# A change to a kernel

A Trainium2 kernel in raw Bass. Each change is traced through the code before it is run; then its result is given, and at the end why.

## The inputs

From the reference program:

~~~python
D_MODEL = 1024
BATCH = 1
SEQ = 256
DEPTH = 1
CHUNK = 64
Q_BLOCK = 128
EPS = 1e-6
D_ATTN = D_MODEL // 2
HEAD_DIM = 64
N_HEADS = D_ATTN // HEAD_DIM
N_IDX_HEADS = 4
IDX_DIM = 64
TOPK_MAX = 256
D_POOL = D_MODEL // 2
POOL_WINDOWS = (2, 4, 8, 16)
N_POOL_GROUPS = len(POOL_WINDOWS)
POOL_GROUP_DIM = D_POOL // N_POOL_GROUPS
N_BRANCH = 2
N_EXPERTS = 32
TOP_K_EXPERTS = 4
D_EXPERT = D_MODEL
SWIGLU_LIMIT = 7.0
SWIGLU_ALPHA = 1.702
_WIDTHS = (D_ATTN, D_ATTN, D_ATTN, N_IDX_HEADS * IDX_DIM, IDX_DIM, N_IDX_HEADS, D_POOL, N_BRANCH * D_MODEL)
D_IN_PROJ = sum(_WIDTHS)
SPLIT_OFFSETS = tuple(int(v) for v in np.cumsum(_WIDTHS)[:-1])
kernel_name = "hybrid_dsa_pool_moe_block"
_drawn_inputs = setup_inputs
def setup_inputs(seed: int = 0) -> dict:
    key = jax.random.key(seed)
    ks = jax.random.split(key, 20)
    f32 = jnp.float32
    nrm = lambda k, shape, s: jax.random.normal(k, shape, f32) * s
    return {
        "x": nrm(ks[0], (BATCH, SEQ, D_MODEL), 1.0),
        "attn_norm_g": 1.0 + nrm(ks[1], (DEPTH, D_MODEL), 0.05),
        "w_in": nrm(ks[2], (DEPTH, D_MODEL, D_IN_PROJ), D_MODEL ** -0.5),
        "q_norm_g": 1.0 + nrm(ks[3], (DEPTH, HEAD_DIM), 0.05),
        "k_norm_g": 1.0 + nrm(ks[4], (DEPTH, HEAD_DIM), 0.05),
        "pool_w": nrm(ks[5], (DEPTH, N_POOL_GROUPS, POOL_GROUP_DIM, POOL_GROUP_DIM), POOL_GROUP_DIM ** -0.5),
        "pool_b": nrm(ks[6], (DEPTH, D_POOL), 0.02),
        "pool_scale": 1.0 + nrm(ks[7], (DEPTH, D_POOL), 0.05),
        "w_branch_attn": nrm(ks[8], (DEPTH, D_ATTN, D_MODEL), D_ATTN ** -0.5),
        "w_branch_pool": nrm(ks[9], (DEPTH, D_POOL, D_MODEL), D_POOL ** -0.5),
        "w_out": nrm(ks[10], (DEPTH, D_MODEL, D_MODEL), D_MODEL ** -0.5),
        "ffn_norm_g": 1.0 + nrm(ks[11], (DEPTH, D_MODEL), 0.05),
        "router_w": nrm(ks[12], (DEPTH, D_MODEL, N_EXPERTS), D_MODEL ** -0.5),
        "router_b": nrm(ks[13], (DEPTH, N_EXPERTS), 0.01),
        "expert_w1": nrm(ks[14], (DEPTH, N_EXPERTS, D_MODEL, 2 * D_EXPERT), D_MODEL ** -0.5),
        "expert_b1": nrm(ks[15], (DEPTH, N_EXPERTS, 2 * D_EXPERT), 0.02),
        "expert_w2": nrm(ks[16], (DEPTH, N_EXPERTS, D_EXPERT, D_MODEL), D_EXPERT ** -0.5),
        "expert_b2": nrm(ks[17], (DEPTH, N_EXPERTS, D_MODEL), 0.02),
    }
def setup_inputs(seed=0):
    import zlib
    import numpy as np
    out = dict(_drawn_inputs(seed))
    spreads = {}
    factors = {'q_norm_g': 4.13, 'k_norm_g': 3.072, 'expert_b1': 5.503, 'expert_b2': 6.362}
    for name, (base, spread) in spreads.items():
        noise = np.random.default_rng([zlib.crc32(name.encode()), seed]).standard_normal(out[name].shape)
        drawn = base * np.exp(spread * noise) if base else spread * noise
        out[name] = __import__('jax').numpy.asarray(drawn.astype(out[name].dtype))
    for name, factor in factors.items():
        out[name] = (out[name] * factor).astype(out[name].dtype)
    return out
~~~

## The kernel

This version passes the check below. Parts that the changes do not touch are left out, as marked.

~~~python
from contextlib import ExitStack
import concourse.bass as bass
# ... lines 3 to 9 stand in the diff
P = 128
BANK = 512
EPS = 1e-6
CHUNK = 64
TOPK_MAX = 256
POOL_WINDOWS = (2, 4, 8, 16)
SWIGLU_LIMIT = 7.0
SWIGLU_ALPHA = 1.702
TOP_EXPERTS = 4
NOT_SELECTED = -1.0e30
INADMISSIBLE = -1.0e38
TAKEN = -3.0e38
SLOTS = 64
FIRST_SLOTS = 64
def block_kernel(nc, x, attn_norm_g, w_in, q_norm_g, k_norm_g, pool_w, pool_b, pool_scale,
                 w_branch_attn, w_branch_pool, w_out, ffn_norm_g, router_w, router_b,
                 expert_w1, expert_b1, expert_w2, expert_b2, out):
    _, T, D = x.shape
    HD = q_norm_g.shape[1]
    DA = w_branch_attn.shape[1]
    H = DA // HD
    G = len(POOL_WINDOWS)
    E = router_w.shape[2]
    FE = expert_w2.shape[2]
    IH, ID = 4, 64
    TT = T // P
    KD = D // P
    KA = DA // P
    TOPK = min(TOPK_MAX, T // 4)
    KEYS = [P * (tt + 1) for tt in range(TT)]
    KEY_AT = [0, KEYS[0]]
    KEYS_ALL = sum(KEYS)
    COL_IQ = 3 * DA
    COL_IK = COL_IQ + IH * ID
    COL_IW = COL_IK + ID
    COL_U = COL_IW + IH
    COL_G = COL_U + DA
    W_IDX = COL_U - COL_IQ
    assert T == 2 * P and D == 1024 and DA == BANK and HD == 64 and FE == D and E == 32
    assert P % CHUNK == 0 and 2 * CHUNK == P and TOPK == CHUNK
    (B_IDX, B_K, B_Q, B_V, B_U, B_G0) = range(6)
    B_WA, B_WP, B_WO = B_G0 + 4, B_G0 + 5, B_G0 + 6
    N_BLOCKS = B_WO + 2
    POSITIONS = 6
    RING = 10
    CHUNK_N = 4096
    W1_ROWS, W2_ROWS = CHUNK_N // (2 * FE), CHUNK_N // D
    W1_CHUNKS, W2_CHUNKS = KD // W1_ROWS, KD // W2_ROWS
    CHUNKS = E * (W1_CHUNKS + W2_CHUNKS)
    SLOT_ORDER = (1, 9, 2, 3, 4, 6, 7, 8, 5, 0)
    with ExitStack() as ctx:
        def sb(name, shape, dt=F32):
            return ctx.enter_context(nc.sbuf_tensor(name, shape, dt))
        def sem(name):
            return ctx.enter_context(nc.semaphore(name))
        ring = sb("ring", [P, RING, CHUNK_N])
# ... lines 66 to 86 left out
        xs = sb("xs", [P, TT, D])
        xn = sb("xn", [P, TT, D])
        work = sb("work", [P, 8, BANK])
# ... lines 90 to 92 left out
        uT = xn[:, 0, :].rearrange("p (g t) -> p g t", g=G)
        sumT = xn[:, 1, :].rearrange("p (g t) -> p g t", g=G)
        mergedT = [xn[:, tt, :].rearrange("p (k t) -> p k t", k=KD) for tt in range(TT)]
        x1T = work[:, 1:5].rearrange("p a (b t) -> p a b t", b=4)
# ... lines 97 to 103 stand in the diff
        bias_pick = sb("bias_pick", [P, SLOTS])
        mod_e = sb("mod_e", [P, E])
        b1_rows = sb("b1_rows", [P, BANK])
        ident = sb("ident", [P, P])
# ... lines 108 to 115 stand in the diff
        gain_rows = sb("gain_rows", [8, P])
        vec_rows = sb("vec_rows", [10, P])
        vecs = sb("vecs", [P, 26])
        V_G1, V_PB, V_PS, V_QK, V_G2 = 0, 8, 12, 16, 18
        pool_wsb = sb("pool_wsb", [P, G, P])
        inv_count = sb("inv_count", [P, G, 16])
        top8 = sb("top8", [P, TT, 8])
        stats = sb("stats", [P, 2, 4 * TT])
        head_ss = sb("head_ss", [P, 2 * TT, H])
        eps = sb("eps", [P, 1])
        neg_max = sb("neg_max", [P, TT, H])
        iw = sb("iw", [P, TT, IH])
        max_l = sb("max_l", [P, TT, H])
        den = sb("den", [P, TT, H])
# ... lines 130 to 143 stand in the diff
        bank = [ctx.enter_context(nc.psum_tensor(f"bank{i}", [P, BANK], F32)) for i in range(8)]
        acc = bank[0:4]
        ps_gate, ps_lin, ps_out, ps_gather = bank[4:8]
        x_in = [sem(f"x_in{i}") for i in range(TT)]
        small_in = sem("small_in")
# ... lines 149 to 155 stand in the diff
            gate_ps gate_sb probT_ps probT_sb attn_ps attn_ok attnT_ps attnT_sb diff_ok
            pooled_ps pooled_sb branch_ps merge_ok mergedT_ps mergedT_sb out_ps x1_ok x1_rms
            x1T_ps x1T_act x1T_dve rw_ok logits2_ps rt_top rt_exp rt_ok weight_ok logits2_read weightT_ps weightT_sb first_pick place_ps
            place_ok most_ok result_dve result_act stored bias_ok""".split()
        s = {n: sem(n) for n in names}
# ... lines 161 to 168 stand in the diff
        block = ctx.enter_context(nc.Block())
        class Chain:
            def __init__(self, eng, step):
                self.eng, self.step, self.n = eng, step, 0
            def link(self, ins):
                self.n += 1
                ins.then_inc(self.step, 1)
                self.eng.wait_ge(self.step, self.n)
        def at_block(i):
            return ring[:, i % POSITIONS, :]
        def block_w(i, width, rows=KD):
# ... lines 180 to 190 left out
        PROB_AT = {u: BANK * j + P * i for j, job in enumerate(PROB_JOBS) for i, u in enumerate(job)}
# ... lines 192 to 194 left out
        def w2_chunk(e, c):
            return (e + 1) * (W1_CHUNKS + W2_CHUNKS) + (W1_CHUNKS - W2_CHUNKS if e < E - 1 else -W2_CHUNKS) + c
        W1_LAST = [w1_chunk(e, W1_CHUNKS - 1) for e in range(E)]
        W2_LAST = [w2_chunk(e, W2_CHUNKS - 1) for e in range(E)]
        def chunk_slot(n):
            return ring[:, SLOT_ORDER[n % RING], :]
        def chunk_landed(n):
            return chunk_in[n % RING], 16 * (n // RING + 1)
# ... lines 203 to 205 left out
        def w2_dram(e, c):
            rows = W2_ROWS * P
            return expert_w2[0][bass.ds(e, 1), c * rows:(c + 1) * rows, :].rearrange("a (p k) n -> p (a k n)", p=P)
        def every(ap, step, j):
            at = j // step * step * P
            return ap[:, at:at + step * P].rearrange("p (n k) -> p k n", k=step)[:, j % step, :]
# ... lines 212 to 218 left out
        def gather_first(pe, tt):
            for k in range(KD):
                at = (k % 4) * P + (k // 4) * SLOTS
                mm = pe.matmul(ps_gather[:, at:at + SLOTS], every(xn[:, tt, :], W1_ROWS, k), pick[:, tt, :],
                               start=(tt == 0 and k == 0), stop=(tt == TT - 1), skip_group_check=True)
            return mm
        def transpose_rows(pe):
# ... lines 226 to 234 stand in the diff
                dst = (ps_gate, ps_lin)[q // 2][SLOTS * (q % 2):SLOTS * (q % 2 + 1), :]
                rows = slice(E * q, E * (q + 1))
                mm = pe.matmul(dst, bias_pick[rows, :], b1_rows[rows, :], start=first, stop=not first, skip_group_check=True)
            return mm
        def up(pe, w, c, bias_first=True):
            for a in range(W1_ROWS):
                k = c * W1_ROWS + a
                at = (k % 4) * P + (k // 4) * SLOTS
                for q in range(4):
                    dst = (ps_gate, ps_lin)[q // 2][SLOTS * (q % 2):SLOTS * (q % 2 + 1), :]
                    col = a * 2 * FE + q * BANK
                    mm = pe.matmul(dst, hTe[:, at:at + SLOTS], w[:, col:col + BANK],
                                   start=(k == 0 and not bias_first), stop=(k == KD - 1 and bias_first), skip_group_check=True)
            return mm
# ... lines 249 to 252 left out
        def down(pe, w, c, rows=range(W2_ROWS)):
            for a in rows:
                k = c * W2_ROWS + a
                at = (k % 4) * P + (k // 4) * SLOTS
                for half in range(2):
                    col = a * D + half * BANK
                    mm = pe.matmul(ps_out[SLOTS * half:SLOTS * (half + 1), :], actT_e[:, at:at + SLOTS],
                                   w[:, col:col + BANK], start=(k == 0), stop=(k == KD - 1))
            return mm
        def scatter(pe, done=None):
            for tt in range(TT):
                for half in range(2):
                    rows = halves(half)
                    mm = pe.matmul(acc[2 * tt + half][:, :], putT[rows, tt * P:(tt + 1) * P], out_e[rows, :],
                                   start=False, stop=True, skip_group_check=True)
                    if done is not None:
                        mm.then_inc(done, 1)
            return mm
        def build_pick(ids, e):
            for tt in range(TT):
                last = nc.vector.tensor_scalar(pick[:, tt, :], ids[:, 0:SLOTS], place[:, tt, bass.ds(e, 1)], None, ALU.is_equal)
            return last
        def build_put(ids, e):
            for tt in range(TT):
                last = nc.vector.tensor_scalar(put[:, tt, :], ids[:, :], place[:, tt, bass.ds(e, 1)],
                                               weight[:, tt, bass.ds(e, 1)], ALU.is_equal, ALU.mult)
            return last
        def build_bias_pick(e):
            return nc.vector.tensor_copy(bias_pick[:, :], mod_e[:, bass.ds(e, 1)].to_broadcast([P, SLOTS]))
# ... lines 282 to 288 left out
        def _(sp):
            for tt in range(TT):
                sp.dma_start(xs[:, tt, :], x[0, tt * P:(tt + 1) * P, :]).then_inc(x_in[tt], 16)
            def used(i):
                done, n = {B_IDX: (s["idx_ps"], 2), B_K: (s["k_ps"], TT), B_Q: (s["q_ps"], TT), B_V: (s["v_ps"], TT),
                           B_U: (s["uT_ps"], 2), B_WA: (s["branch_ps"], 2 * TT), B_WP: (s["branch_ps"], 2 * TT),
                           B_WO: (s["out_ps"], 2 * TT)}.get(i, (s["gate_ps"], TT * (i - B_G0 + 1)))
                sp.wait_ge(done, n)
            def load_block(i):
                if i == B_IDX:
                    dst, src = block_w(i, W_IDX), w_in[0][:, COL_IQ:COL_U]
                elif i < B_WA:
                    col = {B_K: DA, B_Q: 0, B_V: 2 * DA, B_U: COL_U}.get(i, COL_G + (i - B_G0) * BANK)
                    dst, src = block_w(i, BANK), w_in[0][:, col:col + BANK]
                elif i == B_WA:
                    dst, src = block_w(i, D, KA), w_branch_attn[0]
                elif i == B_WP:
                    dst, src = block_w(i, D, KA), w_branch_pool[0]
                else:
                    half = i - B_WO
                    dst, src = block_w(i, D, KD // 2), w_out[0][half * D // 2:(half + 1) * D // 2, :]
# ... lines 310 to 343 left out
            for e in range(1, E):
                if e < E - 1:
                    for c in range(W1_CHUNKS):
                        slot_free(w1_chunk(e + 1, c) - RING)
                        load_w1(e + 1, c)
                for c in range(W2_CHUNKS):
                    slot_free(w2_chunk(e, c) - RING)
# ... lines 351 to 360 stand in the diff
                with sp.Fori(0, PASSES) as r:
                    with sp.Fori(0, E) as e:
                        sp.wait_ge(acc_done, (r * E + e) * (2 * TT) + 2 * TT)
                        for c in range(W1_CHUNKS):
                            sp.dma_start(ring[:, c, :], w1_dram(e, c)).then_inc(f_w, 16)
                        for c in range(W2_CHUNKS):
                            sp.dma_start(ring[:, W1_CHUNKS + c, :], w2_dram(e, c)).then_inc(f_w, 16)
            for j in range(2 * TT):
                tt, cols = j // 2, slice((j % 2) * BANK, (j % 2 + 1) * BANK)
# ... lines 370 to 373 left out
        def _(pool):
            chain = Chain(pool, pool_step)
            chain.link(nc.gpsimd.memset(ident[:, :], 0.0))
            nc.gpsimd.affine_select(out=ident[:, :], in_=ident[:, :], compare_op=ALU.not_equal, fill=1.0,
                                    base=0, pattern=[[-1, P]], channel_multiplier=1).then_inc(s["ident_ok"], 1)
            chain.link(nc.gpsimd.memset(ones[:, :], 1.0))
# ... lines 380 to 387 stand in the diff
            for g, w in enumerate(POOL_WINDOWS):
                nc.gpsimd.tensor_scalar_min(inv_count[:, g, :], inv_count[:, g, :], float(w)).then_inc(s["consts"], 1)
            pool.wait_ge(s["uT_sb"], 2)
            pool.wait_ge(s["inv_ok"], 1)
            src = uT
            for j in range(G):
                dst = (sumT, diffT)[j % 2]
# ... lines 395 to 404 left out
        def _(act):
# ... lines 406 to 493 left out
            for b in range(2):
                act.wait_ge(s["pooled_ps"], b + 1)
                for g in (2 * b, 2 * b + 1):
                    chain.link(nc.scalar.activation(pooledT[:, g, :], bank[b][:, (g % 2) * T:(g % 2 + 1) * T], ACT.Identity,
                                                    bias=vecs[:, V_PB + g:V_PB + g + 1]))
                    nc.scalar.activation(pooledT[:, g, :], pooledT[:, g, :], ACT.Copy,
                                         scale=vecs[:, V_PS + g:V_PS + g + 1]).then_inc(s["pooled_sb"], 1)
            sigmoid(3, 1)
            for j in range(2 * TT):
                act.wait_ge(s["mergedT_ps"], j + 1)
                tt, half = j // 2, j % 2
# ... lines 505 to 534 stand in the diff
            def rows_out(e):
                act.wait_ge(gathered, e)
                nc.scalar.copy(rows_e, ps_gather[:, :]).then_inc(rows_ok, 1)
            def actT_out(e):
                act.wait_ge(actT_ps, e + 1)
# ... lines 540 to 546 stand in the diff
            sigmoid_gate(0)
            putT_out(0)
# ... lines 549 to 576 left out
        def _(dve):
            chain = Chain(dve, dve_step)
# ... lines 579 to 581 left out
            for tt in range(TT):
                dve.wait_ge(s["x_rms"], tt + 1)
                chain.link(nc.vector.reciprocal(stats[:, 0, TT + tt:TT + tt + 1], stats[:, 0, TT + tt:TT + tt + 1]))
                nc.vector.tensor_scalar(xn[:, tt, :], xs[:, tt, :], stats[:, 0, TT + tt:TT + tt + 1], None, ALU.mult).then_inc(s["x_norm"], 1)
            dve.wait_ge(s["vec_ok"], 2)
            for tt in range(TT):
                dve.wait_ge(s["xT_ps"], 2 * tt + 1)
# ... lines 589 to 595 stand in the diff
                nc.vector.tensor_reduce(head_ss[:, n, :], heads(squares), AX_X, ALU.add).then_inc(s["kq_ss"], 1)
                dve.wait_ge(s["kq_rms"], n + 1)
                chain.link(nc.vector.reciprocal(head_ss[:, n, :], head_ss[:, n, :]))
# ... lines 599 to 652 left out
            for j in range(2 * TT):
                tt, half = j // 2, j % 2
                cols = slice(half * BANK, (half + 1) * BANK)
                g_p = gates[:, tt, D + half * BANK:D + (half + 1) * BANK]
                dve.wait_ge(s["branch_ps"], j + 1)
                nc.vector.tensor_tensor(merged[:, tt, cols], bank[2 + 2 * (j % 2)][:, :], gates[:, tt, cols], ALU.mult).then_inc(dve_step, 1)
# ... lines 659 to 715 stand in the diff
            def glu(e):
                dve.wait_ge(gemm1, e + 1)
                nc.vector.tensor_scalar(gate_e, ps_gate[:, :], SWIGLU_LIMIT, None, ALU.min).then_inc(gate_ok, 1)
                nc.vector.tensor_scalar(lin_e, ps_lin[:, :], SWIGLU_LIMIT, -SWIGLU_LIMIT, ALU.min, ALU.max).then_inc(lin_ok, 1)
                dve.wait_ge(gate_ok, e + 1)
                dve.wait_ge(lin_ok, e + 1)
                nc.vector.scalar_tensor_tensor(out=lin_e, in0=lin_e, scalar=1.0, in1=gate_e, op0=ALU.add,
                                               op1=ALU.mult).then_inc(half_ok, 1)
                dve.wait_ge(half_ok, e + 1)
                dve.wait_ge(sig_ok, e + 1)
# ... lines 726 to 731 stand in the diff
                glu(e)
                if e < E - 1:
                    build_bias_pick(e + 1).then_inc(s["bias_ok"], 1)
                    rows_in(e + 1)
                    if e < E - 2:
                        build_pick(slot_id, e + 2).then_inc(pick_ok, 1)
                    dve.wait_ge(put_ps, e + 1)
                    build_put(slot_id, e + 1).then_inc(put_ok, 1)
            most_reg = dve.value_load(most_i[0:1, 0:1], min_val=0, max_val=T)
            with dve.If(most_reg > FIRST_SLOTS):
                with dve.Fori(0, PASSES) as r:
                    dve.wait_ge(acc_done, r * (2 * TT * E) + 2 * TT)
                    nc.vector.tensor_scalar(slot_fb[:, :], slot_fb[:, :], float(SLOTS), None, ALU.add).then_inc(f_ids, 1)
                    with dve.Fori(0, E) as e:
                        n = r * E + e
                        dve.wait_ge(f_ids, r + 2)
                        dve.wait_ge(acc_done, n * (2 * TT) + 2 * TT)
                        build_bias_pick(e)
                        build_pick(slot_fb, e)
                        build_put(slot_fb, e).then_inc(f_pick, 1)
                        dve.wait_ge(f_rowsT, n + 1)
                        rowsT_out().then_inc(f_hT, 1)
                        dve.wait_ge(f_g1, n + 1)
                        nc.vector.tensor_scalar(gate_e, ps_gate[:, :], SWIGLU_LIMIT, None, ALU.min).then_inc(f_gate, 1)
                        nc.vector.tensor_scalar(lin_e, ps_lin[:, :], SWIGLU_LIMIT, -SWIGLU_LIMIT, ALU.min, ALU.max).then_inc(f_lin, 1)
# ... lines 757 to 768 left out
        def _(pe):
# ... lines 770 to 920 left out
            def transpose_merged(tt):
                for half in range(2):
                    pe.wait_ge(s["merge_ok"], 2 * tt + half + 1)
                    if tt:
                        pe.wait_ge(s["mergedT_sb"], half + 1)
                    else:
                        pe.wait_ge(s["attnT_sb"], TT)
# ... lines 928 to 966 stand in the diff
            branches(3)
# ... lines 968 to 1001 stand in the diff
                    pe.wait_ge(actT_sb, e)
                    up_bias(pe)
                pe.wait_ge(hTe_ok, e + 1)
# ... lines 1005 to 1016 stand in the diff
                pe.wait_ge(put_sb, e + 1)
# ... lines 1018 to 1031 stand in the diff
                for tt in range(TT):
                    mm = gather(pe, tt)
                mm.then_inc(gathered, 1)
            def transpose_act_expert(e):
                pe.wait_ge(glu_ok, e + 1)
                transpose_act(pe).then_inc(actT_ps, 1)
            def transpose_rows_expert(e):
                pe.wait_ge(rows_ok, e)
# ... lines 1040 to 1073 stand in the diff
            most_reg = pe.value_load(most_i[0:1, 0:1], min_val=0, max_val=T)
            with pe.If(most_reg > FIRST_SLOTS):
                with pe.Fori(0, PASSES * E) as n:
                    pe.wait_ge(f_pick, n + 1)
# ... lines 1078 to 1118 left out
~~~

## The check

Each version is built for the chip and then run in the instruction-level simulator with its race detector on. The run must end, and the outputs must be finite and agree with the reference within bounds. A version can fail by a data race, a semaphore race, a deadlock, NaN or inf, wrong values, a read of memory that it has not written, or a refusal by the build. The simulator fills memory that was never written with NaN and refuses most reads of bytes that still belong to an earlier tile.

## Change 1, to the kernel above

~~~diff
--- before.py
+++ after.py
@@ -3,7 +3,6 @@
 from concourse import mybir
 F32 = mybir.dt.float32
 I32 = mybir.dt.int32
-U32 = mybir.dt.uint32
 ALU = mybir.AluOpType
 ACT = mybir.ActivationFunctionType
 AX_X = mybir.AxisListType.X
@@ -97,7 +96,6 @@
         hTe, act_e, gate_e, sig_e, lin_e, actT_e = (work[:, i] for i in range(6))
         out_e, rows_e = work[:, 6], work[:, 7]
         g2_rows = work[0:KD // W1_ROWS, 7, 0:W1_ROWS * P]
-        b2_all = work[0:E, 5:7, :].rearrange("p a n -> p (a n)")
         pick = sb("pick", [P, TT, SLOTS])
         put = sb("put", [P, TT, 2 * SLOTS])
         putT = sb("putT", [P, TT * P])
@@ -108,8 +106,8 @@
         ones = sb("ones", [P, P])
         before = sb("before", [P, P])
         slot_id = sb("slot_id", [P, 2 * SLOTS])
-        expert_id = sb("expert_id", [P, TOP_EXPERTS * E])
-        slot_fb = expert_id
+        slot_fb = sb("slot_fb", [P, 2 * SLOTS])
+        b2_rows = sb("b2_rows", [P, D // 4])
         rw = sb("rw", [P, KD, E])
         rb = sb("rb", [P, E])
         unselected = work[:, 3, 0:KEYS_ALL]
@@ -130,14 +128,11 @@
         qk_gain = sb("qk_gain", [P, 1])
         logit = sb("logit", [P, TT, E])
         rt8 = sb("rt8", [P, TT, 8])
-        ri8 = sb("ri8", [P, TT, 8], U32)
-        rid = sb("rid", [P, TT, 8])
-        rexp = sb("rexp", [P, TT, 8])
+        rexp = sb("rexp", [P, TT, E])
         rsum = sb("rsum", [P, TT, 4])
-        onehot = sb("onehot", [P, 2, TOP_EXPERTS * E])
         chosen = sb("chosen", [P, TT, E])
-        weight = sb("weight", [P, TT, E])
-        weightT = pool_wsb[0:E, 0:2, :].rearrange("p g d -> p (g d)")
+        weight = sb("weight", [P, TT, 4 * E])
+        weightT = pool_wsb[:, 0:2, :].rearrange("p g d -> p (g d)")
         place = sb("place", [P, TT, E])
         most = sb("most", [1, 8])
         most_i = sb("most_i", [1, 8], I32)
@@ -149,7 +144,8 @@
         block_in = [sem(f"block_in{i}") for i in range(N_BLOCKS)]
         b2_in = sem("b2_in")
         chunk_in = [sem(f"chunk_in{i}") for i in range(RING)]
-        tail_in = sem("tail_in")
+        TAIL = ((0, 2), (2, 3), (3, 4))
+        tail_in = [sem(f"tail_in{i}") for i in range(len(TAIL))]
         chunk_used = sem("chunk_used")
         names = """gain_in consts inv_ok ident_ok vec_row_ok vec_ps vec_ok x_rms x_norm xT_ps hT_dve hT_act
             idx_ps iw_ps idx_sb iw_sb k_ps q_ps kq_sq kq_ss kq_rms kq_norm dots_ps relu_ok mask_ok v_ps v_sb kT_ps kT_sb qT_ps qT_sb logit_ps masked negmax prob_ok uT_ps uT_sb
@@ -161,8 +157,8 @@
         dve_step, act_step, pool_step = sem("dve_step"), sem("act_step"), sem("pool_step")
         pick_ok, gathered, hTe_ok, gemm1, gate_ok, sig_ok, half_ok, glu_ok = (
             sem(n) for n in "pick_ok gathered hTe_ok gemm1 gate_ok sig_ok half_ok glu_ok".split())
-        put_ok, put_ps, put_sb, actT_ps, actT_sb, gemm2, out_ok, lin_ok, rows_ok, rowsT_ps = (
-            sem(n) for n in "put_ok put_ps put_sb actT_ps actT_sb gemm2 out_ok lin_ok rows_ok rowsT_ps".split())
+        put_ok, put_ps, put_sb, actT_ps, actT_sb, gemm2, out_ok, lin_ok, rows_ok, rowsT_ps, scattered = (
+            sem(n) for n in "put_ok put_ps put_sb actT_ps actT_sb gemm2 out_ok lin_ok rows_ok rowsT_ps scattered".split())
         acc_done = sem("acc_done")
         f_w, f_pick, f_ps, f_hT, f_g1, f_gate, f_sig, f_lin, f_half, f_glu, f_actT, f_actTs, f_g2, f_out, f_ids, f_rows, f_rowsT = (
             sem("f_" + n) for n in "w pick ps hT g1 gate sig lin half glu actT actTs g2 out ids rows rowsT".split())
@@ -226,9 +222,9 @@
             for j in range(4):
                 mm = pe.transpose(ps_gather[:, j * P:(j + 1) * P], every(rows_e, W1_ROWS, j), ident[:, :])
             return mm
-        def transpose_put(pe):
-            for tt in range(TT):
-                mm = pe.transpose(ps_out[:, tt * P:(tt + 1) * P], put[:, tt, :], ident[:, :])
+        def transpose_put(pe, dst=ps_out):
+            for tt in range(TT):
+                mm = pe.transpose(dst[:, tt * P:(tt + 1) * P], put[:, tt, :], ident[:, :])
             return mm
         def up_bias(pe, first=True):
             for q in range(4):
@@ -351,10 +347,9 @@
                     if (e, c) != (E - 1, W2_CHUNKS - 1):
                         load_w2(e, c)
                         continue
-                    n, half = w2_chunk(e, c), CHUNK_N // 2
-                    src = w2_dram(e, c)
-                    sp.dma_start(chunk_slot(n)[:, 0:half], src[:, 0:half]).then_inc(chunk_in[n % RING], 16)
-                    sp.dma_start(chunk_slot(n)[:, half:CHUNK_N], src[:, half:CHUNK_N]).then_inc(tail_in, 16)
+                    n, src = w2_chunk(e, c), w2_dram(e, c)
+                    for i, (a, b) in enumerate(TAIL):
+                        sp.dma_start(chunk_slot(n)[:, a * D:b * D], src[:, a * D:b * D]).then_inc(tail_in[i], 16)
             sp.wait_ge(s["most_ok"], 1)
             most_reg = sp.value_load(most_i[0:1, 0:1], min_val=0, max_val=T)
             with sp.If(most_reg > FIRST_SLOTS):
@@ -380,8 +375,6 @@
             nc.gpsimd.affine_select(out=before[:, :], in_=ones[:, :], compare_op=ALU.is_gt, fill=0.0,
                                     base=0, pattern=[[1, P]], channel_multiplier=-1).then_inc(s["consts"], 1)
             nc.gpsimd.iota(slot_id[:, :], [[0, 2], [1, SLOTS]], base=1, channel_multiplier=0,
-                           allow_small_or_imprecise_dtypes=True).then_inc(s["consts"], 1)
-            nc.gpsimd.iota(expert_id[:, :], [[0, TOP_EXPERTS], [1, E]], base=0, channel_multiplier=0,
                            allow_small_or_imprecise_dtypes=True).then_inc(s["consts"], 1)
             chain.link(nc.gpsimd.iota(inv_count[:, :, :], [[0, G], [1, 16]], base=1, channel_multiplier=0,
                                       allow_small_or_imprecise_dtypes=True))
@@ -505,30 +498,35 @@
                 nc.scalar.copy(mergedT[tt][:, 4 * half:4 * half + 4, :],
                                bank[6 + half][:, :].rearrange("p (k t) -> p k t", k=4)).then_inc(s["mergedT_sb"], 1)
             act.wait_ge(s["attn_ps"], TT)
-            act.dma_start(b2_all, expert_b2[0]).then_inc(b2_in, 16)
-            for tt in range(TT):
-                part = stats[:, 1, 2 * tt:2 * tt + 1]
-                rms = stats[:, 1, 2 * tt + 1:2 * tt + 2]
-                act.wait_ge(s["x1_ok"], 2 * tt + 1)
-                chain.link(nc.scalar.activation(hTe, xs[:, tt, 0:BANK], ACT.Square, accum_out=part))
-                chain.link(nc.scalar.activation(part, part, ACT.Identity, bias=eps[:, 0:1], scale=1.0 / D))
-                for b in range(2 - tt):
-                    act.wait_ge(s["x1T_ps"], 2 * tt + b + 1)
-                    nc.scalar.copy(x1T[:, 2 * tt + b, :, :], bank[4 + 2 * tt + b][:, :].rearrange("p (k t) -> p k t", k=4)).then_inc(s["x1T_act"], 1)
-                act.wait_ge(s["x1_ok"], 2 * tt + 2)
-                chain.link(nc.scalar.activation(hTe, xs[:, tt, BANK:D], ACT.Square, accum_out=rms))
-                nc.scalar.activation(rms, rms, ACT.Sqrt, bias=part, scale=1.0 / D).then_inc(s["x1_rms"], 1)
-                if tt:
-                    act.wait_ge(s["weightT_ps"], 1)
-                    nc.scalar.copy(weightT[:, 0:P], ps_lin[0:E, 0:P]).then_inc(s["weightT_sb"], 1)
+            for q in range(4):
+                act.dma_start(b2_rows[E * q:E * (q + 1), :], expert_b2[0][:, q * D // 4:(q + 1) * D // 4]).then_inc(b2_in, 16)
+            def square_sum(tt, at, n, dst):
+                chain.link(nc.scalar.activation(hTe[:, 0:n], xs[:, tt, at:at + n], ACT.Square, accum_out=dst))
+            part0, rms0, part1, more1, rms1 = (stats[:, 1, i:i + 1] for i in (0, 1, 2, 4, 3))
+            act.wait_ge(s["x1_ok"], 1)
+            square_sum(0, 0, BANK, part0)
+            chain.link(nc.scalar.activation(part0, part0, ACT.Identity, bias=eps[:, 0:1], scale=1.0 / D))
+            act.wait_ge(s["x1_ok"], 2)
+            square_sum(0, BANK, BANK, rms0)
+            nc.scalar.activation(rms0, rms0, ACT.Sqrt, bias=part0, scale=1.0 / D).then_inc(s["x1_rms"], 1)
+            for b in range(2):
+                act.wait_ge(s["x1T_ps"], b + 1)
+                nc.scalar.copy(x1T[:, b, :, :], bank[4 + b][:, :].rearrange("p (k t) -> p k t", k=4)).then_inc(s["x1T_act"], 1)
+            act.wait_ge(s["x1_ok"], 3)
+            square_sum(1, 0, BANK, part1)
+            chain.link(nc.scalar.activation(part1, part1, ACT.Identity, bias=eps[:, 0:1], scale=1.0 / D))
+            act.wait_ge(s["x1_ok"], 4)
+            square_sum(1, BANK, BANK // 2, more1)
+            chain.link(nc.scalar.activation(more1, more1, ACT.Identity, bias=part1, scale=1.0 / D))
+            act.wait_ge(s["x1T_ps"], 3)
+            nc.scalar.copy(x1T[:, 2, :, :], bank[4][:, :].rearrange("p (k t) -> p k t", k=4)).then_inc(s["x1T_act"], 1)
+            act.wait_ge(s["x1_ok"], 5)
+            square_sum(1, 3 * BANK // 2, BANK // 2, rms1)
+            nc.scalar.activation(rms1, rms1, ACT.Sqrt, bias=more1, scale=1.0 / D).then_inc(s["x1_rms"], 1)
+            for tt in range(TT):
                 act.wait_ge(s["rt_top"], tt + 1)
-                nc.scalar.activation(rexp[:, tt, 0:TOP_EXPERTS], rt8[:, tt, 0:TOP_EXPERTS], ACT.Exp,
-                                     bias=rsum[:, tt, 0:1], accum_out=rsum[:, tt, 1:2]).then_inc(s["rt_exp"], 1)
-                if tt == 0:
-                    nc.scalar.activation(stats[:, 0, 0:1], eps[:, 0:1], ACT.Sqrt).then_inc(act_step, 1)
-                    chain.n += 1
-            act.wait_ge(s["weightT_ps"], 2)
-            nc.scalar.copy(weightT[:, P:T], acc[3][0:E, P:T]).then_inc(s["weightT_sb"], 1)
+                nc.scalar.activation(rexp[:, tt, :], logit[:, tt, :], ACT.Exp, bias=rsum[:, tt, 0:1]).then_inc(s["rt_exp"], 1)
+            chain.link(nc.scalar.activation(stats[:, 0, 0:1], eps[:, 0:1], ACT.Sigmoid))
             def sigmoid_gate(e):
                 act.wait_ge(gate_ok, e + 1)
                 nc.scalar.activation(sig_e, gate_e, ACT.Sigmoid, scale=SWIGLU_ALPHA).then_inc(sig_ok, 1)
@@ -540,7 +538,11 @@
                 nc.scalar.copy(actT_e, ps_gate[:, :]).then_inc(actT_sb, 1)
             def putT_out(e):
                 act.wait_ge(put_ps, e + 1)
-                nc.scalar.copy(putT[:, :], ps_out[:, 0:T]).then_inc(put_sb, 1)
+                if e == 0:
+                    nc.scalar.copy(weightT, ps_out[:, T:2 * T]).then_inc(s["weightT_sb"], 1)
+                if e == E - 1:
+                    act.wait_ge(scattered, 1)
+                nc.scalar.copy(putT[:, :], (ps_gather if e == E - 1 else ps_out)[:, 0:T]).then_inc(put_sb, 1)
             def out_out(e):
                 act.wait_ge(gemm2, e + 1)
                 nc.scalar.copy(out_e, ps_out[:, :]).then_inc(out_ok, 1)
@@ -589,7 +591,10 @@
                 gain = vecs[:, V_G1:V_G1 + 4].rearrange("p (k a) -> p k a", a=1).to_broadcast([P, 4, P])
                 nc.vector.tensor_tensor(hT[:, 0:4, tt * P:(tt + 1) * P], bank[2 * tt][:, :].rearrange("p (k t) -> p k t", k=4),
                                         gain, ALU.mult).then_inc(s["hT_dve"], 1)
-            dve.wait_ge(s["consts"], 3 + G)
+            dve.wait_ge(s["ident_ok"], 1)
+            chain.link(nc.vector.tensor_reduce(mod_e[:, :], ident[:, :].rearrange("p (q e) -> p e q", q=4), AX_X, ALU.add))
+            build_bias_pick(0).then_inc(s["bias_ok"], 1)
+            dve.wait_ge(s["consts"], 2 + G)
             nc.vector.reciprocal(inv_count[:, :, :], inv_count[:, :, :]).then_inc(s["inv_ok"], 1)
             def norm_heads(n, src, dst):
                 dve.wait_ge(s["kq_sq"], n + 1)
@@ -659,57 +664,54 @@
                 chain.n += 1
                 chain.link(nc.vector.tensor_tensor(g_p, bank[3 + 2 * (j % 2)][:, :], g_p, ALU.mult))
                 nc.vector.tensor_tensor(merged[:, tt, cols], merged[:, tt, cols], g_p, ALU.add).then_inc(s["merge_ok"], 1)
-            def add_out(j):
-                tt, half = j // 2, j % 2
-                cols = slice(half * BANK, (half + 1) * BANK)
-                dve.wait_ge(s["out_ps"], j + 1)
-                nc.vector.tensor_tensor(xs[:, tt, cols], xs[:, tt, cols], bank[j][:, :], ALU.add).then_inc(s["x1_ok"], 1)
-            hot = onehot[:, 0, :].rearrange("p (k e) -> p k e", k=TOP_EXPERTS)
-            weighted = onehot[:, 1, :].rearrange("p (k e) -> p k e", k=TOP_EXPERTS)
+            def add_out(n, tt, cols, ps):
+                dve.wait_ge(s["out_ps"], n)
+                nc.vector.tensor_tensor(xs[:, tt, cols], xs[:, tt, cols], ps, ALU.add).then_inc(s["x1_ok"], 1)
             def choose(tt):
                 rstd = stats[:, 1, 2 * tt + 1:2 * tt + 2]
                 dve.wait_ge(s["x1_rms"], tt + 1)
                 chain.link(nc.vector.reciprocal(rstd, rstd))
                 dve.wait_ge(s["logits2_ps"], tt + 1)
-                nc.vector.scalar_tensor_tensor(out=logit[:, tt, :], in0=bank[7 - tt][:, 0:E],
+                nc.vector.scalar_tensor_tensor(out=logit[:, tt, :], in0=bank[(7, 4)[tt]][:, 0:E],
                                                scalar=rstd, in1=rb[:, :], op0=ALU.mult, op1=ALU.add).then_inc(s["logits2_read"], 1)
                 dve.wait_ge(s["logits2_read"], tt + 1)
                 chain.link(nc.vector.max(rt8[:, tt, :], logit[:, tt, :]))
-                chain.link(nc.vector.max_index(out=ri8[:, tt, :], in_max=rt8[:, tt, :], in_values=logit[:, tt, :]))
-                chain.link(nc.vector.tensor_copy(rid[:, tt, :], ri8[:, tt, :]))
-                ids = rid[:, tt, 0:TOP_EXPERTS].rearrange("p (k a) -> p k a", a=1).to_broadcast([P, TOP_EXPERTS, E])
-                chain.link(nc.vector.tensor_tensor(hot, expert_id[:, :].rearrange("p (k e) -> p k e", k=TOP_EXPERTS), ids, ALU.is_equal))
-                nc.vector.tensor_reduce(chosen[:, tt, :], onehot[:, 0, :].rearrange("p (k e) -> p e k", k=TOP_EXPERTS), AX_X, ALU.add).then_inc(s["rt_ok"], 1)
+                chain.link(nc.vector.memset(rt8[:, tt, TOP_EXPERTS:8], TAKEN))
+                chain.link(nc.vector.match_replace(out=chosen[:, tt, :], in_to_replace=rt8[:, tt, :],
+                                                   in_values=logit[:, tt, :], imm_value=TAKEN))
+                nc.vector.tensor_scalar(chosen[:, tt, :], chosen[:, tt, :], TAKEN / 2, None, ALU.is_lt).then_inc(s["rt_ok"], 1)
                 nc.vector.tensor_scalar(rsum[:, tt, 0:1], rt8[:, tt, 0:1], -1.0, None, ALU.mult).then_inc(s["rt_top"], 1)
                 nc.vector.tensor_scalar(xn[:, tt, :], xs[:, tt, :], rstd, None, ALU.mult)
             def weigh(tt):
                 dve.wait_ge(s["rt_exp"], tt + 1)
+                chain.link(nc.vector.tensor_tensor(rexp[:, tt, :], rexp[:, tt, :], chosen[:, tt, :], ALU.mult))
+                chain.link(nc.vector.tensor_reduce(rsum[:, tt, 1:2], rexp[:, tt, :], AX_X, ALU.add))
                 chain.link(nc.vector.reciprocal(rsum[:, tt, 2:3], rsum[:, tt, 1:2]))
-                share = rexp[:, tt, 0:TOP_EXPERTS].rearrange("p (k a) -> p k a", a=1).to_broadcast([P, TOP_EXPERTS, E])
-                chain.link(nc.vector.scalar_tensor_tensor(out=weighted, in0=hot, scalar=rsum[:, tt, 2:3], in1=share, op0=ALU.mult, op1=ALU.mult))
-                nc.vector.tensor_reduce(weight[:, tt, :], onehot[:, 1, :].rearrange("p (k e) -> p e k", k=TOP_EXPERTS), AX_X, ALU.add).then_inc(s["weight_ok"], 1)
+                share = rexp[:, tt, :].rearrange("p (a e) -> p a e", a=1).to_broadcast([P, 4, E])
+                nc.vector.tensor_scalar(weight[:, tt, :].rearrange("p (a e) -> p a e", a=4), share, rsum[:, tt, 2:3], None,
+                                        ALU.mult).then_inc(s["weight_ok"], 1)
             def locate(tt):
                 dve.wait_ge(s["place_ps"], tt + 1)
-                nc.vector.scalar_tensor_tensor(out=place[:, tt, :], in0=ps_gate[:, tt * E:(tt + 1) * E], scalar=1.0,
+                nc.vector.scalar_tensor_tensor(out=place[:, tt, :], in0=ps_out[:, tt * E:(tt + 1) * E], scalar=1.0,
                                                in1=chosen[:, tt, :], op0=ALU.add, op1=ALU.mult).then_inc(s["place_ok"], 1)
                 dve.wait_ge(s["place_ok"], tt + 1)
                 nc.vector.tensor_scalar(pick[:, tt, :], slot_id[:, 0:SLOTS], place[:, tt, 0:1], None, ALU.is_equal).then_inc(s["first_pick"], 1)
-            for j in range(3):
-                add_out(j)
+            add_out(1, 0, slice(0, BANK), bank[0][:, :])
+            add_out(2, 0, slice(BANK, D), bank[1][:, :])
+            add_out(3, 1, slice(0, BANK), bank[2][:, :])
+            add_out(4, 1, slice(BANK, BANK + BANK // 2), bank[3][:, 0:BANK // 2])
             choose(0)
-            weigh(0)
-            add_out(3)
-            dve.wait_ge(s["x1T_ps"], 2 * TT)
-            nc.vector.tensor_copy(x1T[:, 3, :, :], bank[7][:, :].rearrange("p (k t) -> p k t", k=4)).then_inc(s["x1T_dve"], 1)
             locate(0)
+            dve.wait_ge(s["x1T_ps"], 4)
+            nc.vector.tensor_copy(x1T[:, 3, 0:2, :], bank[5][:, 0:BANK // 2].rearrange("p (k t) -> p k t", k=2)).then_inc(s["x1T_dve"], 1)
+            add_out(5, 1, slice(BANK + BANK // 2, D), bank[0][:, 0:BANK // 2])
+            dve.wait_ge(s["x1T_ps"], 5)
+            nc.vector.tensor_copy(x1T[:, 3, 2:4, :], bank[1][:, 0:BANK // 2].rearrange("p (k t) -> p k t", k=2)).then_inc(s["x1T_dve"], 1)
             choose(1)
             locate(1)
-            chain.link(nc.vector.tensor_reduce(most[0:1, 0:1], ps_gate[0:1, 2 * E:3 * E], AX_X, ALU.max))
+            chain.link(nc.vector.tensor_reduce(most[0:1, 0:1], ps_out[0:1, 2 * E:3 * E], AX_X, ALU.max))
             nc.vector.tensor_copy(most_i[0:1, 0:1], most[0:1, 0:1]).then_inc(s["most_ok"], 1)
-            chain.link(nc.vector.tensor_reduce(mod_e[:, :], ident[:, :].rearrange("p (q e) -> p e q", q=4), AX_X, ALU.add))
-            build_bias_pick(0).then_inc(s["bias_ok"], 1)
-            weigh(1)
-            nc.vector.tensor_scalar(slot_fb[:, :], slot_id[:, :], float(FIRST_SLOTS - SLOTS), None, ALU.add).then_inc(f_ids, 1)
+            weigh(0)
             def rows_in(e):
                 dve.wait_ge(rowsT_ps, e + 1)
                 rowsT_out().then_inc(hTe_ok, 1)
@@ -726,6 +728,8 @@
                 nc.vector.tensor_tensor(act_e, lin_e, sig_e, ALU.mult).then_inc(glu_ok, 1)
             rows_in(0)
             build_pick(slot_id, 1).then_inc(pick_ok, 1)
+            weigh(1)
+            nc.vector.tensor_scalar(slot_fb[:, :], slot_id[:, :], float(FIRST_SLOTS - SLOTS), None, ALU.add).then_inc(f_ids, 1)
             dve.wait_ge(s["weight_ok"], TT)
             build_put(slot_id, 0).then_inc(put_ok, 1)
             for e in range(E):
@@ -928,39 +932,45 @@
                     for j in range(4):
                         mm = pe.transpose(bank[6 + half][:, j * P:(j + 1) * P], merged[:, tt, (4 * half + j) * P:(4 * half + j + 1) * P], ident[:, :])
                     mm.then_inc(s["mergedT_ps"], 1)
-            def project_out(tt, half, blocks=range(KD)):
+            def project_out(tt, cols, ps, blocks=range(KD)):
                 pe.wait_ge(s["mergedT_sb"], 2 * tt + 2)
                 for k in blocks:
                     w = block_w(B_WO + k // 4, D, KD // 2)
-                    mm = pe.matmul(bank[2 * tt + half][:, :], mergedT[tt][:, k, :],
-                                   w[:, k % 4, half * BANK:(half + 1) * BANK], start=(k == 0), stop=(k == KD - 1))
+                    mm = pe.matmul(ps, mergedT[tt][:, k, :], w[:, k % 4, cols], start=(k == 0), stop=(k == KD - 1))
                 if k == KD - 1:
                     mm.then_inc(s["out_ps"], 1)
-            def transpose_x1(tt, b):
-                pe.wait_ge(s["x1_ok"], 2 * tt + b + 1)
-                for j in range(4):
-                    mm = pe.transpose(bank[4 + 2 * tt + b][:, j * P:(j + 1) * P], every(xs[:, tt, :], W1_ROWS, 4 * b + j), ident[:, :])
+            def transpose_x1(tt, blocks, ps):
+                for j, k in enumerate(blocks):
+                    mm = pe.transpose(ps[:, j * P:(j + 1) * P], every(xs[:, tt, :], W1_ROWS, k), ident[:, :])
                 mm.then_inc(s["x1T_ps"], 1)
-            def route(tt):
-                for k in range(KD):
-                    if k == 0:
-                        pe.wait_ge(s["x1T_act"], 2 + tt)
-                    if tt and k == KD // 2:
-                        pe.wait_ge(s["x1T_dve"], 1)
-                    mm = pe.matmul(bank[7 - tt][:, 0:E], x1T[:, 2 * tt + k // 4, k % 4, :], rw[:, k, :], start=(k == 0), stop=(k == KD - 1))
-                mm.then_inc(s["logits2_ps"], 1)
+            def route(tt, blocks):
+                for k in blocks:
+                    mm = pe.matmul(bank[(7, 4)[tt]][:, 0:E], x1T[:, 2 * tt + k // 4, k % 4, :], rw[:, k, :], start=(k == 0), stop=(k == KD - 1))
+                if k == KD - 1:
+                    mm.then_inc(s["logits2_ps"], 1)
             def place_tokens(tt):
                 pe.wait_ge(s["rt_ok"], tt + 1)
                 for at, w in (((0, before), (E, ones), (2 * E, ones)), ((E, before), (2 * E, ones)))[tt]:
-                    mm = pe.matmul(ps_gate[:, at:at + E], w[:, :], chosen[:, tt, :], start=(tt == 0 and at == 0),
+                    mm = pe.matmul(ps_out[:, at:at + E], w[:, :], chosen[:, tt, :], start=(tt == 0 and at == 0),
                                    stop=True, skip_group_check=True)
                 mm.then_inc(s["place_ps"], 1)
-            def transpose_weight(tt):
-                pe.wait_ge(s["weight_ok"], tt + 1)
-                pe.transpose((acc[3] if tt else ps_lin)[0:E, tt * P:(tt + 1) * P], weight[:, tt, :], ident[:, :]).then_inc(s["weightT_ps"], 1)
-            def start_acc(j):
-                return pe.matmul(acc[j][:, :], weightT[:, (j // 2) * P:(j // 2 + 1) * P], b2_all[:, (j % 2) * BANK:(j % 2 + 1) * BANK],
-                                 start=True, stop=True, skip_group_check=True)
+            def transpose_weight():
+                pe.wait_ge(s["weight_ok"], TT)
+                for tt in range(TT):
+                    pe.transpose(ps_out[:, T + tt * P:T + (tt + 1) * P], weight[:, tt, :], ident[:, :])
+            X1_FIRST = (1, 2)
+            def add_x1(j):
+                return pe.matmul(acc[j][:, :], ident[:, :], xs[:, j // 2, (j % 2) * BANK:(j % 2 + 1) * BANK],
+                                 start=j in X1_FIRST, stop=True, skip_group_check=True)
+            def start_acc():
+                pe.wait_ge(s["weightT_sb"], 1)
+                pe.wait_ge(b2_in, 16 * 4)
+                for order in ((0, 2, 1, 3), (1, 3, 0, 2)):
+                    for i, q in enumerate(order):
+                        j, rows = 2 * (i // 2) + q // 2, slice(E * q, E * (q + 1))
+                        first = j not in X1_FIRST and order[i] == ((0, 2, 1, 3)[i])
+                        pe.matmul(acc[j][:, (q % 2) * T:(q % 2 + 1) * T], weightT[rows, (i // 2) * P:(i // 2 + 1) * P],
+                                  b2_rows[rows, :], start=first, stop=True, skip_group_check=True)
             for j in range(3):
                 branches(j)
             transpose_merged(0)
@@ -968,34 +978,47 @@
             for i in (B_WO, B_WO + 1):
                 pe.wait_ge(block_in[i], 16)
             pe.wait_ge(s["pooled_sb"], G)
-            project_out(0, 0)
+            lo, hi = slice(0, BANK), slice(BANK, D)
+            hi_a, hi_b = slice(BANK, BANK + BANK // 2), slice(BANK + BANK // 2, D)
+            project_out(0, lo, bank[0][:, :])
             transpose_merged(1)
-            project_out(0, 1)
+            project_out(0, hi, bank[1][:, :])
             pe.wait_ge(s["merge_ok"], 2 * TT)
-            project_out(1, 0)
-            transpose_x1(0, 0)
-            transpose_x1(0, 1)
+            project_out(1, lo, bank[2][:, :])
+            pe.wait_ge(s["x1_ok"], 2)
+            transpose_x1(0, range(0, 4), bank[4])
+            transpose_x1(0, range(4, 8), bank[5])
+            project_out(1, hi_a, bank[3][:, 0:BANK // 2])
             pe.wait_ge(s["rw_ok"], 1)
-            project_out(1, 1, range(0, 2))
-            route(0)
-            project_out(1, 1, range(2, 6))
-            pe.wait_ge(s["consts"], 3 + G)
+            pe.wait_ge(s["x1T_act"], 2)
+            route(0, range(KD))
+            pe.wait_ge(s["x1_ok"], 3)
+            transpose_x1(1, range(0, 4), bank[4])
+            project_out(1, hi_b, bank[0][:, 0:BANK // 2], range(0, 5))
+            pe.wait_ge(s["consts"], 2 + G)
             place_tokens(0)
-            transpose_weight(0)
-            project_out(1, 1, range(6, KD))
-            transpose_x1(1, 0)
-            pe.wait_ge(s["logits2_read"], 1)
-            transpose_x1(1, 1)
-            route(1)
-            pe.wait_ge(s["weightT_sb"], 1)
+            pe.wait_ge(s["x1_ok"], 4)
+            transpose_x1(1, range(4, 6), bank[5])
+            project_out(1, hi_b, bank[0][:, 0:BANK // 2], range(5, 7))
             pe.wait_ge(s["first_pick"], 1)
             gather_first(pe, 0)
+            project_out(1, hi_b, bank[0][:, 0:BANK // 2], range(7, 8))
+            pe.wait_ge(s["x1T_act"], 3)
+            route(1, range(0, 4))
+            pe.wait_ge(s["x1T_dve"], 1)
+            route(1, range(4, 6))
+            pe.wait_ge(s["x1_ok"], 5)
+            transpose_x1(1, range(6, 8), bank[1])
+            add_x1(2)
+            pe.wait_ge(s["x1T_dve"], 2)
+            route(1, range(6, 8))
+            pe.wait_ge(s["logits2_read"], 2)
+            pe.wait_ge(s["bias_ok"], 1)
+            up_bias(pe)
             place_tokens(1)
             pe.wait_ge(s["first_pick"], 2)
             gather_first(pe, 1).then_inc(rowsT_ps, 1)
-            def add_x1(j):
-                return pe.matmul(acc[j][:, :], ident[:, :], xs[:, j // 2, (j % 2) * BANK:(j % 2 + 1) * BANK],
-                                 start=False, stop=True, skip_group_check=True)
+            add_x1(1)
             def up_expert(e):
                 if e:
                     pe.wait_ge(s["bias_ok"], e + 1)
@@ -1005,12 +1028,9 @@
                 for c in range(W1_CHUNKS):
                     n = w1_chunk(e, c)
                     pe.wait_ge(*chunk_landed(n))
-                    mm = up(pe, chunk_slot(n), c, bias_first=e > 0)
+                    mm = up(pe, chunk_slot(n), c)
                     if c < W1_CHUNKS - 1:
                         mm.then_inc(chunk_used, 1)
-                if e == 0:
-                    pe.wait_ge(s["bias_ok"], 1)
-                    mm = up_bias(pe, first=False)
                 mm.then_inc(gemm1, 1)
             def down_expert(e):
                 pe.wait_ge(actT_sb, e + 1)
@@ -1018,14 +1038,21 @@
                 for c in range(W2_CHUNKS):
                     n = w2_chunk(e, c)
                     pe.wait_ge(*chunk_landed(n))
-                    if n < CHUNKS - 1:
-                        mm = down(pe, chunk_slot(n), c)
-                    else:
-                        down(pe, chunk_slot(n), c, range(0, W2_ROWS // 2))
-                        pe.wait_ge(tail_in, 16)
-                        mm = down(pe, chunk_slot(n), c, range(W2_ROWS // 2, W2_ROWS))
+                    mm = down(pe, chunk_slot(n), c)
                     if c < W2_CHUNKS - 1:
                         mm.then_inc(chunk_used, 1)
+                mm.then_inc(gemm2, 1)
+            def down_last():
+                pe.wait_ge(actT_sb, E)
+                pe.wait_ge(out_ok, E - 1)
+                n = w2_chunk(E - 1, 0)
+                pe.wait_ge(*chunk_landed(n))
+                down(pe, chunk_slot(n), 0)
+                scatter(pe).then_inc(scattered, 1)
+                n = w2_chunk(E - 1, 1)
+                for i, (a, b) in enumerate(TAIL):
+                    pe.wait_ge(tail_in[i], 16)
+                    mm = down(pe, chunk_slot(n), 1, range(a, b))
                 mm.then_inc(gemm2, 1)
             def gather_expert(e):
                 pe.wait_ge(pick_ok, e)
@@ -1040,34 +1067,34 @@
                 transpose_rows(pe).then_inc(rowsT_ps, 1)
             def transpose_put_expert(e):
                 pe.wait_ge(put_ok, e + 1)
-                if e:
+                if e and e < E - 1:
                     pe.wait_ge(out_ok, e)
-                transpose_put(pe).then_inc(put_ps, 1)
+                transpose_put(pe, ps_gather if e == E - 1 else ps_out).then_inc(put_ps, 1)
             up_expert(0)
-            transpose_weight(1)
+            transpose_weight()
             transpose_put_expert(0)
             gather_expert(1)
-            pe.wait_ge(s["weightT_sb"], 2)
-            pe.wait_ge(b2_in, 16)
-            for j in range(2 * TT):
-                start_acc(j)
             transpose_act_expert(0)
             transpose_rows_expert(1)
             for e in range(E - 1):
                 up_expert(e + 1)
+                if e == 0:
+                    start_acc()
                 if e + 2 < E:
                     gather_expert(e + 2)
                 down_expert(e)
                 transpose_act_expert(e + 1)
                 if e + 2 < E:
                     transpose_rows_expert(e + 2)
-                pe.wait_ge(out_ok, e + 1)
-                scatter(pe)
+                    pe.wait_ge(out_ok, e + 1)
+                    scatter(pe)
                 transpose_put_expert(e + 1)
                 if e == E // 2:
                     for j in range(2 * TT):
-                        add_x1(j)
-            down_expert(E - 1)
+                        if j not in X1_FIRST:
+                            add_x1(j)
+            down_last()
+            pe.wait_ge(put_sb, E)
             pe.wait_ge(out_ok, E)
             scatter(pe, acc_done)
             pe.wait_ge(s["most_ok"], 1)
~~~

### Trace

1. The hunks, in order.
- The U32 name goes.
- `b2_all` in `work` becomes `b2_rows` [P,256].
- `slot_fb` becomes its own tensor, and `expert_id` goes.
- `ri8`, `rid` and `onehot` go. `rexp` and `weight` widen, and `weightT` takes 128 partitions.
- `tail_in` becomes three semaphores, and `scattered` is new.
- `transpose_put` takes a destination.
- The SP tail load goes in three pieces.
- The Pool `consts` total drops by one.
- ACT: b2 goes in four DMAs, with new square sums, x1T copies and a full-width Exp. `putT_out` gets special cases.
- DVE: `mod_e` is built early, expert choice uses `match_replace`, and there are five `add_out` calls.
- PE: `project_out` is called five times. Bank use changes in `transpose_x1`, `route` and `place_tokens`. `up_bias` moves early, and `start_acc` and `down_last` are new.

2. Space. Added floats per partition: 128 + 256 + 48 + 192 = 624. Removed: 128 + 16 + 16 + 256 = 416. Growth is 832 bytes. The printed allocations come to 196608 (ring, xs, xn, work) plus 15856, which is 212464 bytes against about 212,800. Lines 66 to 86 and 90 to 92 are left out, so the total cannot be formed. No refusal follows from printed lines.

3. `consts`. Pool increments once for `before`, once for `slot_id` and G times for `inv_count`: 2 + G. Both waits now say `2 + G`, so they agree.

4. Choice of experts. `rt8[4:8]` is set to TAKEN (-3e38), which no logit equals. `match_replace` writes TAKEN at the four maxima, and `is_lt TAKEN/2` gives 1 there and 0 elsewhere. Each step is linked, and `rt_ok` is on the last write. The weights are exp times `chosen`, divided by their sum, as before.

5. Mean square for tile 1. Indices `(0, 1, 2, 4, 3)` give part1=2, more1=4, rms1=3; `choose(1)` reads index 3. The bias chain adds all three pieces and eps. The values hold.

6. x1 transposes and banks. `x1T_ps` reaches 1 and 2 (banks 4, 5), 3 (bank 4), 4 (bank 5) and 5 (bank 1). Bank 4 is rewritten after `x1T_act` 2. `route(1)` starts in bank 4 after `x1T_act` 3. Bank 5's second transpose also follows `x1T_act` 2. Bank 1 is rewritten after `x1_ok` 5, which follows its read at `x1_ok` 2. `up_bias` writes banks 4 and 5 after `logits2_read` 2 and `x1T_dve` 1. All of these are ordered.

7. Could PE and DVE wait on each other here? PE passes `x1_ok` 4 because DVE issues four `add_out` calls before `choose(0)`. `choose(0)` needs `x1_rms` 1 and `logits2_ps` 1, both reachable. `locate(0)` needs `place_ps` 1, issued before PE waits on `first_pick`. `add_out(5)` needs `out_ps` 5, which comes before PE waits on `x1_ok` 5. There is no cycle.

8. `out_ps`. `project_out` increments when its last block is k=7. The calls are (0, lo) giving 1, (0, hi) giving 2, (1, lo) giving 3, (1, hi_a) giving 4, and hi_b split as `range(0, 5)`, `range(5, 7)`, `range(7, 8)` giving 5. The old kernel gave 4 in all. Who else waits on it? SP's `used`: `B_WO: (s["out_ps"], 2 * TT)`, which is 4. The diff does not touch that line.

9. What does that wait guard? B_WO = 11 and B_WO+1 = 12 stand at `ring[:, i % POSITIONS, :]`, slots 5 and 0. `SLOT_ORDER = (1, 9, 2, 3, 4, 6, 7, 8, 5, 0)` puts chunk 8 in slot 5 and chunk 9 in slot 0. `w2_chunk(0, 0)` = 6 + 4 - 2 = 8 and `w2_chunk(0, 1)` = 9, so expert 0's w2 lands exactly on the w_out blocks. As n < RING, no earlier chunk use frees these slots, so the freeing wait must be on the block.

10. Does anything later hold SP back until hi_b is done? After `out_ps` 4 comes from hi_a, PE still runs `route(0)`, `transpose_x1(1, range(0, 4), bank[4])` and then `project_out(1, hi_b, ..., range(0, 5))`. This reads `block_w(B_WO + k // 4, ...)`: k=0..3 from slot 5, k=4 from slot 0. Calls for k=5, 6 and 7 read slot 0 even later, after `first_pick`. With SP released at 4, the DMA writes of chunks 8 and 9 have no edge from these reads. The SP load lines 310 to 343 are left out; the printed table entry is the only shown release for B_WO. The default entry could not serve block 12: it would ask `gate_ps` for 16, while four gate blocks give 8. The suspicion stands as a PE read against a DMA write.

11. `start_acc`. Pass (0,2,1,3) gives j=0,1,2,3 and pass (1,3,0,2) gives the same j with the other column halves. Banks 0 and 3 get start on the first; the second half finds clear bits and overwrites. Banks 1 and 2 were started by `add_x1` over the whole bank. Row slices of `weightT` and `b2_rows` both start at 32q. The b2 wait is 64, the full total of four DMAs. This is sound.

12. `ps_out` at expert 0. Place results are read before `weight_ok` 2, so `transpose_weight` is ordered behind them. ACT copies `weightT` after `put_ps` 1; matmuls complete in program order, so that increment covers the weight transposes, as the Trainium skill's TensorE page states.

13. The last expert. `down_last` waits `out_ok` E-1, and `putT` still holds E-2 because ACT waits on `scattered`. The put transpose goes to bank 7, whose rows were consumed before `hTe_ok` E. Could ACT reach `putT_out(E-1)` before `actT_out(E-1)`? PE would then wait for `actT_sb` E for ever; the ACT loop is in the left-out lines 549 to 576, so this stays open. The tail pieces (0,2), (2,3), (3,4) each have a semaphore and PE waits for 16 on each.

14. `up_bias` now runs before the first W1 chunk. `bias_ok` 1 covers `bias_pick`; the landing of `b1_rows` depends on unseen waits, so nothing is concluded.

15. Ranking. The stale count of 4 in `used(B_WO)` against five projections is met in the middle of the kernel, before any expert work completes, and the missing edge exists on every schedule. The last-expert order is only a possibility and comes far later. The expected result is a data race on ring slots 5 and 0 between SP's load of expert 0's w2 and PE's hi_b projection.

Verdict before the run: it fails with a data race (chance of passing: 8 in 100).

### Result

The version failed with a data race.

~~~text
RaceCondition: Single-core race (core 0)
READ(ring) without proper synchronization with prior op WRITE(ring) that updates chunk_in8 to 16, but this READ only waited on chunk_in8 >= 0. The prior op is SDMA packets on HWDGE queue of SP (qSPDynamicHW) engines 0,1,2,3,4,5,6,7,8,9,10,11,12,13,14,15 (#23 on engine 0).
Prior Instruction I-88 :  SP DMACopy wait:S[out_ps]>=4 out=[dt.float32@ring_set+20480:[[40960, 128], [1, 4096]]] in=[dt.float32@in_expert_w2_dram_set:[[4096, 128], [1, 4096]]] queue=qSPDynamicHW mode=Copy oob_is_err=True cce_op=AluOpType.bypass single_packet=False ant_dge_precooked=True  update:S[chunk_in8]+=16
Current Instruction I-2500 :  PE Matmult wait:S[mergedT_sb]>=4 out=[dt.float32@bank0_set:[[512, 128], [1, 256]]] in=[dt.float32@ring_set+21248:[[40960, 128], [1, 256]], dt.float32@xn_set+1024:[[2048, 128], [1, 128]]] start_tensor_calc=True stop_tensor_calc=False tile_size=(128, 128) tile_position=(0, 0) 
~~~

## Trying a fix

Step 9 ties ring slot 5 to chunk 8, and step 10 finds the missing edge. The message's I-88 is SP's write of that slot, signalling `chunk_in8` and released at `out_ps` >= 4; I-2500 is hi_b's matmul into bank 0. `used` must count the fifth increment.

~~~diff
--- before.py
+++ after.py
@@ -289,5 +289,5 @@
                 done, n = {B_IDX: (s["idx_ps"], 2), B_K: (s["k_ps"], TT), B_Q: (s["q_ps"], TT), B_V: (s["v_ps"], TT),
                            B_U: (s["uT_ps"], 2), B_WA: (s["branch_ps"], 2 * TT), B_WP: (s["branch_ps"], 2 * TT),
-                           B_WO: (s["out_ps"], 2 * TT)}.get(i, (s["gate_ps"], TT * (i - B_G0 + 1)))
+                           B_WO: (s["out_ps"], 2 * TT + 1)}.get(i, (s["gate_ps"], TT * (i - B_G0 + 1)))
                 sp.wait_ge(done, n)
             def load_block(i):
~~~

At `out_ps` 5 hi_b's last matmul, k=7, has completed, and matmuls complete in order, so slots 5 and 0 are both free. No space is added. PE reaches that fifth increment without chunk 8 or 9, so no printed wait closes a cycle. What remains is the left-out ACT loop around `putT_out(E - 1)`, and whether `b1_rows` has landed before the early `up_bias`. Both probably hold, so a pass is likely. Chance of passing: 85 in 100.

The patched version failed with a data race.

~~~text
PsumBankConflict: PSUM bank conflict (core 0): PE WRITE(bank0) and the earlier PE WRITE(bank0) both use PSUM bank 0, partitions 0-31, and nothing orders them: the earlier instruction is PE instruction #522 and engine PE is only synchronized with PE instructions through #485. PSUM collision: two Tensor Engine matmuls from different row tiles (stationary operands at SBUF partitions 0 and 32, tiling mode 32x128) write the same PSUM bank quadrant (partitions 0-127 and 0-127) without ordering. The PE array runs different row tiles of one tiling mode concurrently; on trn2 this is NRT error 1004 (PSUM_COLLISION) at 4 or more fp32 columns per matmul and silently wrong sums at 1-2 columns. Order the two with a semaphore wait, or put them on different banks. (neuron-cc's scheduler fences such pairs, in a pass concourse does not run; Tile serializes the accesses to each PSUM bank.)
[cut]
~~~

### A second try, on top of the first

The first fault is gone: the run now stops later, at a fault that it hid. In `start_acc`, order (0, 2, 1, 3) sends q=0 to bank 0, and order (1, 3, 0, 2) sends q=1 there. Their operands start at partitions 0 and 32, the message's two row tiles; the rest is cut. Banks 1, 2 and 3 likewise pair q=2 with 3, 1 with 0 and 3 with 2. Splitting b2 into `b2_rows` set this off, and step 11 checked only the bits. The Trainium skill's PSUM page leaves row tiles on one bank to software. Column halves share a bank, so other banks cannot separate them, but each pass uses four different banks. One semaphore wait between the passes therefore supplies all four orders. `up_bias` gives its two row tiles per bank different quadrants, and `scatter` gives its halves different banks.

~~~diff
--- before.py
+++ after.py
@@ -160,5 +160,5 @@
         put_ok, put_ps, put_sb, actT_ps, actT_sb, gemm2, out_ok, lin_ok, rows_ok, rowsT_ps, scattered = (
             sem(n) for n in "put_ok put_ps put_sb actT_ps actT_sb gemm2 out_ok lin_ok rows_ok rowsT_ps scattered".split())
-        acc_done = sem("acc_done")
+        acc_done, acc_half = sem("acc_done"), sem("acc_half")
         f_w, f_pick, f_ps, f_hT, f_g1, f_gate, f_sig, f_lin, f_half, f_glu, f_actT, f_actTs, f_g2, f_out, f_ids, f_rows, f_rowsT = (
             sem("f_" + n) for n in "w pick ps hT g1 gate sig lin half glu actT actTs g2 out ids rows rowsT".split())
@@ -970,6 +970,9 @@
                         j, rows = 2 * (i // 2) + q // 2, slice(E * q, E * (q + 1))
                         first = j not in X1_FIRST and order[i] == ((0, 2, 1, 3)[i])
-                        pe.matmul(acc[j][:, (q % 2) * T:(q % 2 + 1) * T], weightT[rows, (i // 2) * P:(i // 2 + 1) * P],
-                                  b2_rows[rows, :], start=first, stop=True, skip_group_check=True)
+                        mm = pe.matmul(acc[j][:, (q % 2) * T:(q % 2 + 1) * T], weightT[rows, (i // 2) * P:(i // 2 + 1) * P],
+                                       b2_rows[rows, :], start=first, stop=True, skip_group_check=True)
+                    if order[0] == 0:
+                        mm.then_inc(acc_half, 1)
+                        pe.wait_ge(acc_half, 1)
             for j in range(3):
                 branches(j)
~~~

The fourth matmul of the first pass raises `acc_half`. Matmuls complete in order, so the wait covers all four banks before the second pass writes them from other row tiles. PE waits only on an instruction it has already issued, so no cycle arises, and `start_acc` runs once, so the count is 1. One semaphore is added. The left-out ACT order around `putT_out(E - 1)` is still unproved, and later experts have not been shown clean, but a pass is likely. Chance of passing: 83 in 100.

The patched version passed the check.

The run confirms both repairs: `out_ps` at `2 * TT + 1` and one wait between the two passes of `start_acc`. Both cure their faults in the simulator; the patched version was not run on a chip. `acc_half` gives up the overlap between the passes, and no run tested the hunks one by one. "step 11 checked only the bits" is false: that step also checked the row slices and the b2 wait. The first try's list of what remained left out the row tiles of `start_acc`. That the raised count also holds back the load into slot 0 rests on the left-out lines 310 to 343; the pass agrees with it.

## Why change 1 failed

A release must cover the last read of the slot that it frees; the code's own count sets it. In the kernel before the change, the fourth increment came from the final `project_out(1, 1, range(6, KD))`, so 4 covered every read.

On a chip nothing holds the load back either, so `hi_b` can multiply expert weights in place of `w_out` and give wrong values.

The second rule, from the Trainium skill's PSUM page, is that TensorE writes from different row tiles of one tiling mode must not run at the same time in one bank and quadrant, even in disjoint columns. The old `start_acc` wrote each bank once, with operands that all started at partition 0, so no bank met two row tiles there. No chip was run.

The trace in hindsight. Steps 8 to 10 decided the first fault. The same exposure for slot 0 is likely but not named in the message. Step 10 partly leaned on the left-out load lines 310 to 343, and the printed `S[out_ps]>=4` confirms that link for slot 5.

Step 11's "This is sound" is false: its count of bits and starts holds, but it missed the order that two row tiles need in one bank.

Three side statements are false as well. Step 1 says that `project_out` is called five times; it is called seven times and gives five increments. Step 10 says that the calls for k=5, 6 and 7 all come after `first_pick`; `range(5, 7)` runs before that wait and only `range(7, 8)` after it. Step 1 also calls `start_acc` new; the diff rewrites a `start_acc(j)` that was there before. None of the three changes the argument on the first fault, since all the `hi_b` calls follow `out_ps` 4.

Steps 2, 13 and 14 left doubts open on unseen lines. The failing run was built, which settles the space question. The patched version keeps the `putT_out` and `b1_rows` arrangements of steps 13 and 14 and passed, so neither stopped the simulated run.

To carry over. When a change alters how often a semaphore is incremented, or which reads come after an increment, as a matmul group split into more pieces does, recount every wait on that semaphore, including the load queue's buffer-release table outside the diff, against the last access that the wait must cover. When it splits an operand over row tiles, also check which of them write one PSUM bank and quadrant, and order those with a semaphore wait or move them to different banks or quadrants.
